# A change to a kernel

A Trainium2 kernel in raw Bass. Each change is traced through the code before it is run; then its result is given, and at the end why.

## The inputs

From the reference program:

~~~python
D_MODEL = 1024
BATCH = 1
SEQ = 512
DEPTH = 1
N_MIXERS = 2
N_META = 16
FOX_HEADS = 16
FOX_HEAD_DIM = D_MODEL // FOX_HEADS
FOX_Q_BLOCK = 128
HGRN_EXPAND = 128
HGRN_HEADS = D_MODEL // HGRN_EXPAND
HGRN_DK = HGRN_EXPAND
HGRN_DV = D_MODEL // HGRN_HEADS
HGRN_CHUNK = 64
FFN_HIDDEN = -(-8 * D_MODEL // (3 * 256)) * 256
N_FOX = (DEPTH + N_MIXERS - 1) // N_MIXERS
N_HGRN = DEPTH // N_MIXERS
EPS = 1e-6
GLA_HEADS = 4
GLA_DK = D_MODEL // 2 // GLA_HEADS
GLA_DV = D_MODEL // GLA_HEADS
GLA_GATE_RANK = 16
GLA_GATE_TAU = 16.0
GLA_CHUNK = 64
GLA_IN = 2 * GLA_HEADS * GLA_DK + GLA_HEADS * GLA_DV + GLA_GATE_RANK + GLA_HEADS * GLA_DV
MLA_HEADS = 8
MLA_NOPE = 128
MLA_ROPE = 64
MLA_V = D_MODEL // MLA_HEADS
MLA_Q_LORA = D_MODEL // 4
MLA_KV_LORA = D_MODEL // 8
MLA_IN = MLA_Q_LORA + MLA_KV_LORA + MLA_ROPE
MLA_SCALE = (MLA_NOPE + MLA_ROPE) ** -0.5
ROPE_THETA = 10000.0
Q_BLOCK = 128
MOE_GROUPS = 8
MOE_PER_GROUP = 8
MOE_EXPERTS = MOE_GROUPS * MOE_PER_GROUP
def setup_inputs(seed=0):
    out = dict(first_inputs(seed))
    for name, value in second_inputs(seed + 1).items():
        if name != "x":
            out[name + "_2"] = value
    return out
def setup_inputs(seed=0):
    import zlib
    import numpy as np
    out = dict(_drawn_inputs(seed))
    spreads = {}
    factors = {'attn_norm': 3.454, 'fox_q_norm': 5.936, 'fox_k_norm': 4.235, 'ffn_norm': 4.125}
    for name, (base, spread) in spreads.items():
        noise = np.random.default_rng([zlib.crc32(name.encode()), seed]).standard_normal(out[name].shape)
        drawn = base * np.exp(spread * noise) if base else spread * noise
        out[name] = __import__('jax').numpy.asarray(drawn.astype(out[name].dtype))
    for name, factor in factors.items():
        out[name] = (out[name] * factor).astype(out[name].dtype)
    return out
~~~

## The kernel

This version passes the check below. Parts that the changes do not touch are left out, as marked.

~~~python
from contextlib import ExitStack
import concourse.bass as bass
from concourse import mybir
F32 = mybir.dt.float32
F32R = mybir.dt.float32r
I32 = mybir.dt.int32
U32 = mybir.dt.uint32
ALU = mybir.AluOpType
ACT = mybir.ActivationFunctionType
AX = mybir.AxisListType.X
P = 128
EPS = 1e-6
# ... lines 13 to 15 left out
C = 32
# ... lines 17 to 19 left out
class Count:
    def __init__(self, eng, sem):
        self.eng, self.sem, self.n = eng, sem, 0
    def inc(self, ins):
        self.n += 1
        return ins.then_inc(self.sem, 1)
    def wait(self):
        self.eng.wait_ge(self.sem, self.n)
    def link(self, ins):
        self.inc(ins)
        self.wait()
# ... lines 31 to 33 left out
def program(nc, x, meta_tokens, attn_norm, ffn_norm, final_norm, fox_w_in, fox_b_f, fox_q_norm, fox_k_norm,
            fox_w_out, ffn_w_in, ffn_w_out, attn_norm_2, ffn_norm_2, final_norm_2, gla_w_in, gla_w_gate,
            gla_b_gate, gla_out_norm, gla_w_o, moe_w_group, moe_w_expert, moe_w1, moe_w3, moe_w2, out):
    _, SEQ, D = x.shape
    META = meta_tokens.shape[0]
    T = SEQ // P
# ... lines 40 to 55 left out
    EXPERTS = moe_w_expert.shape[2]
# ... lines 57 to 64 left out
    with ExitStack() as ctx:
        def sb(name, cols, dt=F32):
            return ctx.enter_context(nc.sbuf_tensor(name, [P, cols], dt))
        def sem(name):
            return ctx.enter_context(nc.semaphore(name))
        ps = ctx.enter_context(nc.psum_tensor("ps", [P, 8 * 512], F32))
        def bank(b, n=1):
            return ps[:, b * 512:(b + n) * 512]
# ... lines 73 to 77 left out
        xres_t = sb("xres", T * D)
        hT_t, hTr = with_halves("hT", KD * SEQ, 0, KD * SEQ)
        xn_t = sb("xn", T * D)
# ... lines 81 to 83 left out
        gainrow = sb("gainrow", D)
# ... lines 85 to 93 left out
        rstd = sb("rstd", 8)
# ... lines 95 to 103 left out
        tri, strict, ones, amask, gmask = (small(P) for _ in range(5))
# ... lines 105 to 114 left out
        xres = xres_t[:, :].rearrange("p (t d) -> p t d", t=T)
        hT = wring[:, W_SLOTS * 4096:].rearrange("p (k s) -> p k s", k=KD)
        hTh = [hTr[:, k * SEQ:(k + 1) * SEQ] for k in range(KD)]
        xn = xn_t[:, :].rearrange("p (t d) -> p t d", t=T)
# ... lines 119 to 123 left out
        at = [0]
# ... lines 125 to 196 left out
        s_row2 = sem("later_gainrow_in")
        s_cst = sem("constants_made")
        s_pool = sem("pool_self")
        s_ms = sem("mean_square_ready")
        s_pw = sem("root_taken")
        s_dve = sem("dve_self")
# ... lines 203 to 261 left out
        s_rt = sem("gla_rows_turned")
        s_rtA = sem("gla_rows_high_half")
        s_rtD = sem("gla_rows_low_half")
        s_hnrow = sem("moe_input_ready")
# ... lines 266 to 272 stand in the diff
        s_xw = sem("router_maxima")
        s_pre = sem("prefix_ready")
        s_cntc = sem("counts_out")
        s_tabs = sem("extra_blocks_counted")
# ... lines 277 to 283 left out
        s_M = sem("places_ready")
# ... lines 285 to 311 left out
        WG = gla_w_in[0].rearrange("(k p) n -> p k n", p=P)
        WGO = gla_w_o[0].rearrange("(k p) n -> p k n", p=P)
        tiles, tile_names, tile_at, tile_ready, tile_release = [], [], {}, {}, {}
# ... lines 315 to 318 left out
        def add_tile(name, cols, parts, release=None, ends=None, hold=None):
            w = len(tiles)
            slot = w % W_SLOTS
            k = max(a + n for a, n, _, _ in parts)
# ... lines 323 to 387 left out
        for name, c0, n in (("a", 2 * QK + D, 1), ("q", 0, 1), ("k", QK, 1), ("v", 2 * QK, 2), ("r", 2 * QK + D + RANK, 2)):
            for j in range(n):
# ... lines 390 to 395 left out
                parts = [(0, KD, 0, WG[:, :, c0 + j * 512:c0 + j * 512 + cols])]
# ... lines 397 to 406 left out
        NR = GROUPS + EXPERTS
# ... lines 408 to 412 left out
        def chunk_views(c):
# ... lines 414 to 418 left out
            if k is None:
                n = src.shape[1] * src.shape[2]
                return (src,) + tuple(wsplit[:, o + i * 512:o + i * 512 + n].rearrange("p (k n) -> p k n", k=src.shape[1]) for i in range(2))
# ... lines 422 to 424 left out
        def high_half(act, c):
# ... lines 426 to 442 left out
            act.copy(hi, src).then_inc(s_hi, 1)
# ... lines 444 to 458 left out
            t = c // 2
            n = 2 if t < T - 1 else 1
            return t * 2 * GH + (h + 1) * n if n == 1 else t * 2 * GH + 2 * h + c % 2 + 1
        ROW_BANKS = [(6, 7), (6, 7), (1, 2), (6, 7)]
# ... lines 463 to 468 stand in the diff
            return row_part(hTr[:, :], t, i)
        def row_low(t, i):
            return row_part(bigr[:, 12288:12288 + KD * SEQ], t, i)
        def row_bank(t, i):
# ... lines 473 to 511 left out
        R = BUNCH * C
        assert R == P and EXPERTS % BUNCH == 0
# ... lines 514 to 516 left out
        mhT = [arena[:, 256 + i * 64:256 + i * 64 + KF * C] for i in range(2)]
        place = arena[:, 384:384 + R]
        val, gate2, gate_more, vrel, vover, gates = (arena[:, 512 + i * 2 * T:512 + (i + 1) * 2 * T] for i in range(6))
# ... lines 520 to 528 left out
        def gate_inputs(g):
            at = 512 if isinstance(g, int) and g == 0 else 512 + 2 * T
# ... lines 531 to 553 left out
        ohs = rpart(T * EXPERTS, T)
        em = rpart(T * EXPERTS, T)
        rtm = rpart(T * EXPERTS, T)
        rpart(T * EXPERTS)
        iog, ioe, one64 = rpart(EXPERTS), rpart(EXPERTS), rpart(EXPERTS)
        cnt, ob, obs = (rpart(EXPERTS) for _ in range(3))
        gm8, em8 = rpart(8 * T, T), rpart(8 * T, T)
        gsel, gwt = rpart(T), rpart(T)
        gexp = rpart(T * GROUPS, T)
        esel, rk, stt, bl, q1 = (rpart(2 * T) for _ in range(5))
# ... lines 564 to 566 left out
        ohall = arena[:, 640 + T * NR:640 + T * NR + 2 * T * EXPERTS].rearrange("p (a n) -> p a n", a=2 * T)
        ohp = arena[:, 640 + T * NR + 3 * T * EXPERTS:640 + T * NR + 5 * T * EXPERTS].rearrange("p (a n) -> p a n", a=2 * T)
# ... lines 569 to 573 left out
        def _(sp):
            for t in range(T):
                sp.dma_start(xres[:, t, :], x[0, t * P:(t + 1) * P, :]).then_inc(s_x[t], 16)
# ... lines 577 to 581 left out
            for w, (slot, dmas, release) in enumerate(tiles):
# ... lines 583 to 586 left out
                elif name == "wo0":
                    sp.wait_ge(s_mB, first_of["f", 0] + 1)
                    sp.dma_start(gainrow[:, :], final_norm.rearrange("(a n) -> a n", a=1).to_broadcast([P, D])).then_inc(s_row, 16)
# ... lines 590 to 603 left out
                if w >= W_SLOTS:
                    sp.wait_ge(*tiles[w - W_SLOTS][2])
# ... lines 606 to 611 left out
                if w == 0:
                    sp.dma_start(fweights, W0[:, :, 4 * D + HEADS - C:4 * D + HEADS]).then_inc(s_wf, 16)
                if w == W_SLOTS - 1:
                    sp.dma_start(bf[:, :], fox_b_f.to_broadcast([P, HEADS])).then_inc(s_small, 16)
                    sp.dma_start(outn[:, :], gla_out_norm.to_broadcast([P, GV])).then_inc(s_small, 16)
                    sp.wait_ge(s_wz, 1)
                    for g in range(4):
                        sp.dma_start(wgate[g * C:g * C + RANK, :], gla_w_gate[0]).then_inc(s_small, 16)
# ... lines 620 to 659 left out
            for t in range(T):
                sp.wait_ge(s_fin, t + 1)
                if t < T - 1:
                    sp.dma_start(out[0, t * P:(t + 1) * P, :], xres[:, t, :]).then_inc(s_out, 16)
            for i in range(2):
                c = slice(i * (D // 2), (i + 1) * (D // 2))
                sp.wait_ge(s_fin, T + i)
                sp.dma_start(out[0, (T - 1) * P:T * P, c], xres[:, T - 1, c]).then_inc(s_out, 16)
            sp.wait_ge(s_out, 16 * (T + 1))
        @block.scalar
        def _(act):
# ... lines 671 to 689 left out
            def tp_out(n, gain):
                for k in range(KD):
                    act.wait_ge(s_tp, KD * n + (n > 0) + k + 1)
                    act.activation(hTh[k], bank(k), ACT.Copy, scale=gain[:, k:k + 1]).then_inc(s_tpA, 1)
# ... lines 694 to 715 left out
            def proj_out(tile):
                for u, (name, j, t, eng) in enumerate(unitsB):
# ... lines 718 to 720 left out
                    if eng == "A" and (name, j) == tile:
                        act.wait_ge(s_mB, u + 1)
                        if u < T:
                            act.wait_ge(s_pw, t + 2)
# ... lines 725 to 730 left out
                        else:
                            act.activation(qkvg[:, t, o:o + 512], bank(u % 8), ACT.Copy, scale=rstd[:, t:t + 1]).then_inc(s_eA, 1)
            g_at = chunk_at["g0"]
            def before_chunk(c):
# ... lines 735 to 750 left out
                if c == chunk_at["g1"] + KD - 1:
# ... lines 752 to 754 left out
                    act.activation(rsq[:, :], rsq[:, :], ACT.Exp, scale=-0.5).then_inc(s_hr, 1)
# ... lines 756 to 760 left out
            act.activation(KTm, bank(3)[:, 0:PAIRS * META], ACT.Copy, scale=kgain).then_inc(s_qkA, 1)
            def qk_out(p, i):
# ... lines 763 to 766 left out
                if i == 0:
                    act.activation(QT[p % 2], src, ACT.Copy, scale=qgain).then_inc(s_qkA, 1)
                else:
# ... lines 770 to 772 left out
                    act.activation(KT[p % 2][:, META:L], src, ACT.Copy, scale=kgain).then_inc(s_qkA, 1)
# ... lines 774 to 793 left out
            def out_high(p):
                act.wait_ge(s_prod, p + 1)
                act.copy(hTh[p], prod_o).then_inc(s_ohi, 1)
# ... lines 797 to 846 left out
            def gla_proj_out(kind):
                for u, (name, j, t, eng) in enumerate(unitsG):
                    if name == kind:
                        act.wait_ge(s_mG, u + 1)
                        if name == "q":
                            act.activation(qT[:, t, :], bank(u % 8), ACT.Copy, scale=float(GK) ** -0.5).then_inc(s_gA, 1)
# ... lines 853 to 859 left out
            def factors(h):
# ... lines 861 to 863 left out
                act.activation(Ex[0], D1, ACT.Exp, scale=1 / TAU).then_inc(s_gac, 1)
                act.activation(Ex[1], D1, ACT.Exp, scale=-1 / TAU).then_inc(s_gac, 1)
                act.activation(Ex[2], gg[:, h, :], ACT.Exp, scale=1 / TAU).then_inc(s_gac, 1)
                act.activation(Ex[3], D2, ACT.Exp, scale=1 / TAU).then_inc(s_gac, 1)
                act.activation(decay[:, h * NCH:(h + 1) * NCH].rearrange("p (c a) -> p c a", a=1),
                               gg[:, h, :].rearrange("p (c s) -> p c s", c=NCH)[:, :, CH - 1:CH],
                               ACT.Exp, scale=1 / TAU).then_inc(s_gac, 1)
            def before_gla(c):
# ... lines 872 to 879 left out
                for h, (j, k) in enumerate(HEAD_AT):
                    if c == chunk_at[f"gr{j}"] - ffn_end + k + CK_SLOTS:
                        act.wait_ge(s_gU, 2 * h + 1)
                        act.copy(kst[:, h, :, :], bank(headbank(h)).rearrange("p (t d) -> p t d", t=T)).then_inc(s_kst, 1)
# ... lines 884 to 891 left out
            def rows_out(t):
                for i in range(2):
                    act.wait_ge(s_rt, 2 * t + i + 1)
                    act.copy(row_high(t, i), row_bank(t, i)).then_inc(s_rtA, 1)
# ... lines 896 to 907 left out
            def row_squares(t):
                act.wait_ge(s_res, 29 + t)
                squares(5, t, xres[:, t, :])
            def turned_out(t):
                if t == 3:
                    act.wait_ge(s_lg, 2)
                for i in range(2):
                    act.wait_ge(s_tt, 2 * t + i + 1)
                    act.copy(tile_turned(t)[:, 4 * i:4 * i + 4, :], bank(TURN_BANKS[t % 2][i]).rearrange("p (k s) -> p k s", k=4)).then_inc(s_tc, 1)
            row_squares(0)
            row_squares(1)
            turned_out(0)
            row_squares(2)
            turned_out(1)
# ... lines 922 to 934 stand in the diff
            def xT_out(g, i, b):
                act.wait_ge(s_xTp, g * 2 + i + 1)
                act.copy(xeT[:, 4 * i:4 * i + 4, :].rearrange("p k r -> p (k r)"), bank(b)).then_inc(s_xT, 1)
            def placesT_out(g, i, b):
                act.wait_ge(s_ST, g + 1)
                act.copy(S4[i], bank(b)).then_inc(s_S4, 1)
# ... lines 941 to 945 left out
            def y_out(b, j, rows):
                act.wait_ge(s_my, b + 1)
                for n in range(2):
                    last = act.copy(rows[:, n * YG:(n + 1) * YG], bank(6 + j % 2)[n * C:(n + 1) * C, 0:YG])
                last.then_inc(s_myA, 1)
            def y_rows(b):
                return Y[b % BUNCH * C:(b % BUNCH + 1) * C, :]
# ... lines 953 to 956 left out
            def y_high(g, done, src, dst, gate):
# ... lines 958 to 960 left out
                act.activation(dst, src, ACT.Copy, scale=gate).then_inc(s_yh, 1)
# ... lines 962 to 969 left out
            for b in range(EXPERTS):
                g, r = divmod(b, BUNCH)
# ... lines 972 to 975 left out
                if b == EXPERTS - 1:
                    act.wait_ge(s_cm, 8 * (BUNCHES - 1))
                    act.wait_ge(s_gc, BUNCHES)
                    act.activation(gated_places, S4[(BUNCHES - 1) % 3].bitcast(F32), ACT.Copy, scale=gatecol[:, BUNCHES - 1:BUNCHES]).then_inc(s_S4g, 1)
# ... lines 980 to 1032 left out
        def _(pe):
# ... lines 1034 to 1224 left out
            def pv(p, half, between=None):
# ... lines 1226 to 1231 left out
                pe.matmul(bank(OB)[:, (i - 1) * P:(i + 1) * P], mv[:, p * P:(p + 1) * P], PTm[half], start=True, stop=False,
                          skip_group_check=True)
# ... lines 1234 to 1439 left out
            def state_updates(t):
                for h in range(GH):
                    for c in (2 * t, 2 * t + 1):
                        if c < NCH - 1:
                            if c >= 2:
                                pe.wait_ge(s_S2, (c - 2) * GH + (h | 1) + 1)
                            rows = slice(c % 2 * CH, (c % 2 + 1) * CH)
                            pe.matmul(ubank(h, c), kst[rows, h, t, :], gv[rows, t, h * GV:(h + 1) * GV],
                                      start=True, stop=True).then_inc(s_U, 1)
            def in_tile(t):
                for h in range(GH):
                    if t >= 2:
                        pe.wait_ge(s_go, (t - 2) * GH + (h | 1) + 1)
                    last = pe.matmul(obank(h, t), atm[:, h, t, :], gv[:, t, h * GV:(h + 1) * GV], start=(h % 2 == 0), stop=False,
                                     skip_group_check=True)
                    if t == 0:
                        last.then_inc(s_in, 1)
            def from_states(cs):
                for h in range(GH):
                    for c in cs:
                        rows = slice(c % 2 * CH, (c % 2 + 1) * CH)
                        pe.wait_ge(s_S2, (c - 1) * GH + h + 1)
                        pe.matmul(obank(h, c // 2)[rows, :], qiT[:, h, c * CH:(c + 1) * CH], St[:, h, c % 2, :],
                                  start=False, stop=(c % 2 == 1), skip_group_check=True).then_inc(s_in, 1)
# ... lines 1464 to 1477 left out
            def turned(t):
                pe.wait_ge(s_res, 28 + t + 1)
                for i in range(2):
                    wait(pe, s_tc, 2 * (t - 2) + i + 1)
                    for q in range(4):
                        k = 4 * i + q
                        last = pe.transpose(bank(TURN_BANKS[t % 2][i])[:, q * P:(q + 1) * P], xres[:, t, k * P:(k + 1) * P], ident[:, :])
                    last.then_inc(s_tt, 1)
            def logits(t):
                for k in range(KD):
                    if k % 4 == 0:
                        pe.wait_ge(s_tc, 2 * t + k // 4 + 1)
                    last = pe.matmul(bank(LOGIT_BANKS[t])[:, 0:NR], tile_turned(t)[:, k, :], rtw[:, k, :], start=(k == 0), stop=(k == KD - 1))
                last.then_inc(s_lg, 1)
            def first_pair():
                turned(0)
                turned(1)
                pe.wait_ge(s_rtg, 1)
                logits(0)
# ... lines 1497 to 1515 stand in the diff
                for t in range(T):
                    last = pe.matmul(bank(5)[:, 0:3], one_hots(g)[1][:, t, :], gate_inputs(g)[:, column(0, t), :], start=(t == 0), stop=(t == T - 1))
                last.then_inc(s_gcP, 1)
            def tokens(g, n, tiles=range(T)):
                pe.wait_ge(s_M, g * T + tiles[-1] + 1)
                for t in tiles:
                    last = pe.matmul(bank(n), one_hots(g)[1][:, t, :], xn[:, t, n * 512:(n + 1) * 512], start=(t == 0), stop=(t == T - 1))
                if t == T - 1:
                    last.then_inc(s_G, 1)
# ... lines 1525 to 1534 left out
            def gate_up(j, slot, r, ready):
                w13 = w13_slot(slot)
                o = bank(2 + j % 2)
                for k in range(KD):
# ... lines 1539 to 1541 left out
                    for i in range(4):
                        last = pe.matmul(o[i * C:(i + 1) * C, 0:2 * HG], xeT[:, k, r * C:(r + 1) * C], w[:, :, i // 2, :, i % 2],
                                         start=(k == 0), stop=(k == KD - 1), skip_group_check=True)
# ... lines 1545 to 1549 left out
            def hidden(j):
                for i in range(2):
                    r = slice(i * HG, (i + 1) * HG)
                    last = pe.matmul(bank(4)[r, 0:HG], mhid[j % 2], ident[:, r], start=True, stop=True, skip_group_check=True)
# ... lines 1554 to 1558 left out
            def down(j, slot):
                w2 = w2_slot(slot)
                for k in range(KF):
                    for n in range(4):
                        last = pe.matmul(bank(6 + j % 2)[n * C:(n + 1) * C, 0:YG], mhT[j % 2][:, k * C:(k + 1) * C], w2[:, k, n * YG:(n + 1) * YG],
                                         start=(k == 0), stop=(k == KF - 1), skip_group_check=True)
# ... lines 1565 to 1578 left out
            def by_token(i, place_rows, hi, lo, done):
                t, n = divmod(i, 2)
                v = place_rows[:, t * P:(t + 1) * P]
                pe.matmul(bank(n), v, lo[:, n * 512:(n + 1) * 512], start=True, stop=False)
                pe.matmul(bank(n), v, hi[:, n * 512:(n + 1) * 512], start=False, stop=True).then_inc(done, 1)
            def bunch_by_token(g, i):
                if i == 0:
                    pe.wait_ge(s_S4, g + 1)
# ... lines 1587 to 1601 stand in the diff
                g, r = divmod(b, BUNCH)
                more = g + 1 < BUNCHES
                if b == EXPERTS - 2:
                    pe.wait_ge(s_tabs, 1)
                    n_over = pe.value_load(ovf_i[0:1, SPILL:SPILL + 1], min_val=0, max_val=SPILL)
# ... lines 1607 to 1625 left out
                elif g == 0:
                    if b == 1:
                        expert_out(0)
                        tokens(1, 0)
                        pe.wait_ge(s_gates, 1)
                        gate_column(0)
                    elif b == 2:
                        expert_out(1)
                        tokens(1, 1)
# ... lines 1635 to 1642 left out
                elif r == 0:
                    if more:
                        wait(pe, s_add, 8 * (g - 2) + 7)
                        tokens(g + 1, 0)
# ... lines 1647 to 1719 left out
        def _(dve):
            me = Count(dve, s_dve)
            roots = Count(dve, s_ms)
            def rms_scale(dst, src, n):
                roots.inc(dve.tensor_scalar(dst, src, 1.0 / n, EPS, ALU.mult, ALU.add))
                dve.wait_ge(s_pw, roots.n)
# ... lines 1726 to 1733 left out
            def normed_tile(t, n_ss):
                dve.wait_ge(s_ss, n_ss)
                rms_scale(rstd[:, t:t + 1], ss[:, t:t + 1], D)
                dve.tensor_scalar(xn[:, t, :], xres[:, t, :], rstd[:, t:t + 1], None, ALU.mult).then_inc(s_xn, 1)
# ... lines 1738 to 1750 left out
            dve.wait_ge(s_pw, 1)
            dve.tensor_scalar(metan, metax, rstd[0:META, T:T + 1], None, ALU.mult).then_inc(s_xn, 1)
# ... lines 1753 to 1756 left out
            dve.tensor_scalar(qgain, qgain, float(HD) ** -0.5, None, ALU.mult).then_inc(s_gain, 1)
            tp_out(0, gcols[:, 0:KD])
            for t in range(T):
                dve.wait_ge(s_pw, t + 2)
                dve.tensor_scalar(diag[:, t * P:(t + 1) * P], ident[:, :], rstd[:, t:t + 1], None, ALU.mult).then_inc(s_diag, 1)
            dve.wait_ge(s_tp, KD + 1)
            dve.tensor_tensor(hTm, bank(7)[:, 0:KD * META].rearrange("p (k s) -> p k s", k=KD),
                              gcols[:, 0:KD].unsqueeze(2).to_broadcast([P, KD, META]), ALU.mult).then_inc(s_tpD, 1)
# ... lines 1765 to 1769 left out
            dve.tensor_reduce(sel[:, :], ident[:, :].rearrange("p (g n) -> p n g", g=4)[:, C - H:C, :], AX, ALU.add).then_inc(s_sel, 1)
            dve.wait_ge(s_rb, 1)
            dve.tensor_copy(rstd_of_token, bank(7)).then_inc(s_rb, 1)
            for u, (name, j, t, eng) in enumerate(unitsB):
# ... lines 1774 to 1782 left out
                elif name == "ft":
                    dve.wait_ge(s_small, 16 * 6)
                    dve.tensor_tensor(zf[0:META, T * H:], b[0:META, T * H:(T + 1) * H], bf[0:META, :], ALU.add)
                    dve.tensor_tensor(zf[:, 0:T * H].rearrange("p (t h) -> p t h", t=T), b[:, 0:T * H].rearrange("p (t h) -> p t h", t=T),
                                      bf[:, :].unsqueeze(1).to_broadcast([P, T, H]), ALU.add).then_inc(s_eD, 1)
# ... lines 1788 to 1803 left out
                else:
                    o = {"q": 0, "k": D, "v": 2 * D}[name] + j * 512
                    dve.tensor_scalar(qkvg[:, t, o:o + 512], b, rstd[:, t:t + 1], None, ALU.mult).then_inc(s_eD, 1)
                if (name, j, t) in (("q", 1, T - 1), ("g", 0, T - 1)):
                    for n in range(7) if name == "q" else range(7, 9):
                        rows = P if n < 8 else META
                        dve.wait_ge(s_sqh, n + 1)
                        dve.tensor_reduce(ssq[0:rows, n * H:(n + 1) * H], scr[n % 2][0:rows, :].rearrange("p (h d) -> p h d", h=H),
                                          AX, ALU.add).then_inc(s_rs, 1)
# ... lines 1813 to 1881 left out
            def norm_tile(n_ss, n_res):
                def norm(t):
# ... lines 1884 to 1886 left out
                    dve.tensor_scalar(xn[:, t, :], xres[:, t, :], rstd[:, t:t + 1], None, ALU.mult).then_inc(s_xn, 1)
# ... lines 1888 to 1903 left out
            def gained(t):
                dve.wait_ge(s_res, 16 + T + t + 1)
                dve.tensor_tensor(xn[:, t, :], xres[:, t, :], gainrow[:, :], ALU.mult).then_inc(s_yg, 1)
# ... lines 1907 to 1913 left out
            def second_row(t):
                dve.wait_ge(s_pw, root_at[0, t])
                dve.scalar_tensor_tensor(out=xres[:, t, :], in0=xres[:, t, :], scalar=rstd[:, t:t + 1], in1=gainrow[:, :],
                                         op0=ALU.mult, op1=ALU.mult).then_inc(s_x2, 1)
            def normed_row(t):
                dve.wait_ge(s_pw, root_at[1, t])
                dve.tensor_scalar(xn[:, t, :], xn[:, t, :], both[:, t:t + 1], None, ALU.mult).then_inc(s_xn, 1)
# ... lines 1921 to 1987 left out
            for h in range(GH):
                dve.wait_ge(s_gU, 2 * h + 2)
                dve.tensor_tensor(atm[:, h, :, :], bank(headbank(h) + 1).rearrange("p (t s) -> p t s", t=T),
                                  gmask[:, :].unsqueeze(1).to_broadcast([P, T, P]), ALU.mult).then_inc(s_atm, 1)
# ... lines 1992 to 2000 left out
            def gla_out(t, heads=range(GH)):
                dve.wait_ge(s_pw, out_root[t])
# ... lines 2003 to 2036 left out
            def moe_row(t):
                dve.wait_ge(s_row2, 16)
                dve.scalar_tensor_tensor(out=xn[:, t, :], in0=xres[:, t, :], scalar=rstd[:, t:t + 1], in1=gainrow[:, :],
                                         op0=ALU.mult, op1=ALU.mult).then_inc(s_hnrow, 1)
            def moe_scale(t):
                dve.wait_ge(s_res, 24 + T + t + 1)
                dve.wait_ge(s_ss, 17 + t + 1)
                roots.inc(dve.tensor_scalar(rstd[:, t:t + 1], ss[:, t:t + 1], 1.0 / D, EPS, ALU.mult, ALU.add))
            def moe_input(t):
                moe_scale(t)
                dve.wait_ge(s_pw, roots.n)
                moe_row(t)
            def output_added(j, t):
                dve.wait_ge(s_mO, 24 + j * T + t + 1)
                d = xres[:, t, j * 512:(j + 1) * 512]
                dve.tensor_tensor(d, d, bank(SUM_BANKS[j][t]), ALU.add).then_inc(s_res, 1)
            for t in range(T):
                output_added(0, t)
            for t in range(T - 1):
                output_added(1, t)
# ... lines 2057 to 2059 left out
            def over(v, n):
                return v.unsqueeze(1).to_broadcast([v.shape[0], n, v.shape[1]])
            def along(v, n):
                return v.unsqueeze(2).to_broadcast([v.shape[0], v.shape[1], n])
            def blocks_before(dst, v, less):
                me.link(dve.tensor_scalar(dst, v, 1.0 / C, 0.5 / C - 0.5 - less / C, ALU.mult, ALU.add))
# ... lines 2066 to 2110 stand in the diff
                    dve.wait_ge(s_E, g * T + t + 1)
                    dve.scalar_tensor_tensor(out=m[:, t, :], in0=place, scalar=v[:, column(1, t):column(1, t) + 1], in1=e0[:, t, :],
                                             op0=ALU.is_equal, op1=ALU.add).then_inc(s_M, 1)
                for t in tiles:
                    dve.tensor_scalar(e0[:, t, :], place, v[:, column(0, t):column(0, t) + 1], None, ALU.is_equal).then_inc(s_E, 1)
                    if t > tiles[0]:
                        second(t - 1)
                second(t)
            def bunch_choices(g):
# ... lines 2120 to 2122 left out
                if g:
                    me.link(dve.tensor_scalar(vrel, val, -float(R * g), None, ALU.add))
                choices(g, vrel if g else val)
            def places(g, col):
                v, g2, more = gate_sums(g)
                dve.wait_ge(s_gcP, g + 1)
                dve.tensor_scalar(first_here, v, placecol, None, ALU.is_equal).then_inc(s_gt, 1)
                dve.wait_ge(s_gt, g * 2 + 1)
                dve.tensor_tensor(gate_tmp, first_here, more, ALU.mult).then_inc(s_gt, 1)
                dve.wait_ge(s_gt, g * 2 + 2)
# ... lines 2133 to 2154 stand in the diff
            me.link(dve.tensor_tensor_scan(obe, one64, ob, 0.0, ALU.mult, ALU.add))
            me.inc(dve.tensor_copy(ovf_i[0:1, SPILL:SPILL + 1], obe[0:1, EXPERTS - 1:EXPERTS]))
            me.link(dve.tensor_tensor(obs, obe, ob, ALU.subtract))
            me.link(dve.tensor_tensor(ohp, ohall, over(obs, 2 * T), ALU.mult))
            me.link(dve.tensor_reduce(stt, ohp, AX, ALU.add))
            me.link(dve.tensor_scalar(q1, rk, C - 0.5, None, ALU.is_ge))
            me.link(dve.scalar_tensor_tensor(out=bl, in0=stt, scalar=EXPERTS - 1.0, in1=esel, op0=ALU.add, op1=ALU.subtract))
            me.link(dve.tensor_tensor(bl, bl, q1, ALU.mult))
            me.link(dve.tensor_tensor(bl, bl, esel, ALU.add))
# ... lines 2164 to 2170 stand in the diff
            me.link(dve.tensor_tensor(first_choices(gate2), by_choice(gates[:, 0:T]), by_choice(x1), ALU.mult))
            dve.tensor_tensor(first_choices(gate_more), by_choice(gates[:, 0:T]), first_choices(gate2), ALU.subtract).then_inc(s_gates, 1)
            def extra_blocks(b):
                if b == 1:
                    me.inc(dve.tensor_tensor(ovm[0:1, :, :], over(obe[0:1, :], SPILL), along(ovc[0:1, :], EXPERTS), ALU.is_lt))
                elif b == 2:
                    me.wait()
                    me.link(dve.tensor_reduce(ovf[0:1, 0:SPILL], ovm[0:1, :, :], AX, ALU.add))
# ... lines 2179 to 2184 left out
            def y_out(b, j, rows):
                dve.wait_ge(s_my, b + 1)
                for n in range(2, 4):
                    last = dve.tensor_copy(rows[:, n * YG:(n + 1) * YG], bank(6 + j % 2)[n * C:(n + 1) * C, 0:YG])
                last.then_inc(s_myD, 1)
            def y_of(b):
                if b % BUNCH == 0:
                    wait(dve, s_yl, b // BUNCH)
                y_out(b, b, Y[b % BUNCH * C:(b % BUNCH + 1) * C, :])
            def hT_out(b, j):
# ... lines 2195 to 2197 left out
                dve.tensor_copy(mhT[j % 2], bank(4)[:, 0:KF * C]).then_inc(s_mhTe, 1)
# ... lines 2199 to 2206 left out
            def added(i, ready, at, done):
                t, n = divmod(i, 2)
                d = xres[:, t, n * 512:(n + 1) * 512]
                dve.wait_ge(ready, at + 1)
# ... lines 2211 to 2215 left out
            for b in range(EXPERTS):
                g, r = divmod(b, BUNCH)
# ... lines 2218 to 2279 left out
            dve.wait_ge(s_row2, 32)
            def finish(t):
                dve.wait_ge(s_pw, roots.n)
# ... lines 2283 to 2298 left out
        def _(pool):
# ... lines 2300 to 2348 left out
            def masked_rows(p):
                for i in range(T):
                    pool.wait_ge(s_cb[p % 2][i], 16 * (p // 2 + 1))
                    own = cb[p % 2][i][:, :, KEYS[i] - P:KEYS[i]]
                    pool.tensor_tensor(own, own, amask[:, :].unsqueeze(1).to_broadcast([P, 2, P]), ALU.add).then_inc(s_cbm, 1)
# ... lines 2354 to 2364 left out
            pool.tensor_tensor(mk, mk, rsq[0:META, 8 * H:9 * H].unsqueeze(2).to_broadcast([META, H, HD]), ALU.mult).then_inc(s_kam, 1)
# ... lines 2366 to 2382 left out
            for t in range(T):
                root(both[:, t:t + 1])
                root(rstd[:, t:t + 1])
# ... lines 2386 to 2392 left out
            for h in range(GH):
                low_halves(ends[h - 1] if h else ffn_end + CK_SLOTS, ends[h])
                if h == 0:
                    pool.wait_ge(s_x2, T)
                    pool.dma_start(gainrow[:, :], ffn_norm_2.to_broadcast([P, D])).then_inc(s_row2, 16)
# ... lines 2398 to 2404 left out
            def gate_gained(t):
                pool.wait_ge(s_er, T + t + 1)
                v = gr[:, t, :].rearrange("p (h n) -> p h n", h=GH)
                pool.tensor_tensor(v, v, outn[:, :].unsqueeze(1).to_broadcast([P, GH, GV]), ALU.mult).then_inc(s_gr, 1)
# ... lines 2409 to 2417 left out
            pool.tensor_tensor(rtw, rtw, rgain.unsqueeze(2).to_broadcast([P, KD, NR]), ALU.mult).then_inc(s_rtg, 1)
            small = dict(base=0, allow_small_or_imprecise_dtypes=True)
            me.inc(pool.iota(iog, pattern=[[1, GROUPS], [0, PER]], channel_multiplier=0, **small))
            me.inc(pool.iota(ioe, pattern=[[1, EXPERTS]], channel_multiplier=0, **small))
            me.inc(pool.iota(place, pattern=[[1, R]], channel_multiplier=0, **small))
            me.inc(pool.iota(placecol, pattern=[[0, 1]], channel_multiplier=1, **small))
# ... lines 2424 to 2429 stand in the diff
_INS = ['x', 'meta_tokens', 'attn_norm', 'ffn_norm', 'final_norm', 'fox_w_in', 'fox_b_f', 'fox_q_norm', 'fox_k_norm',
        'fox_w_out', 'ffn_w_in', 'ffn_w_out', 'attn_norm_2', 'ffn_norm_2', 'final_norm_2', 'gla_w_in_2',
        'gla_w_gate_2', 'gla_b_gate_2', 'gla_out_norm_2', 'gla_w_o_2', 'moe_w_group_2', 'moe_w_expert_2',
        'moe_w1_2', 'moe_w3_2', 'moe_w2_2']
def kernel(**inputs):
# ... lines 2435 to 2440 left out
    for name in _INS:
        a = _np.ascontiguousarray(inputs[name])
        arrays[f"in_{name}_dram"] = a
        args.append(nc.dram_tensor(f"in_{name}_dram", a.shape, _mybir.dt.from_np(a.dtype), kind="ExternalInput").ap())
    args.append(nc.dram_tensor("out_0_dram", inputs["x"].shape, _mybir.dt.float32, kind="ExternalOutput").ap())
# ... lines 2446 to 2448 left out
~~~

## The check

Each version is built for the chip and then run in the instruction-level simulator with its race detector on. The run must end, and the outputs must be finite and agree with the reference within bounds. A version can fail by a data race, a semaphore race, a deadlock, NaN or inf, wrong values, a read of memory that it has not written, or a refusal by the build. The simulator fills memory that was never written with NaN and refuses most reads of bytes that still belong to an earlier tile.

## Change 1, to the kernel above

~~~diff
--- before.py
+++ after.py
@@ -266,7 +266,7 @@
         s_tt = sem("tile_turned")
         s_tc = sem("turned_tile_out")
         s_rtg = sem("router_weights_scaled")
-        s_rte = sem("router_exp")
+        s_rte = sem("last_row_scaled_then_router_exp")
         s_lg = sem("router_logits_by_token")
         s_oh = sem("one_hots_ready")
         s_gates = sem("gates_ready")
@@ -463,6 +463,7 @@
         SUM_BANKS = [(4, 5, 3, 0), (1, 2, 6, 7)]
         TURN_BANKS = [(0, 3), (4, 5)]
         LOGIT_BANKS = SUM_BANKS[1]
+        ROOTS_AHEAD_OF_ROUTER = 1 + 6 * T
         def row_part(v, t, i):
             return v.rearrange("p (k s) -> p k s", k=KD)[:, 4 * i:4 * i + 4, t * P:(t + 1) * P]
         def row_high(t, i):
@@ -922,13 +923,15 @@
             turned_out(2)
             row_squares(3)
             turned_out(3)
+            act.wait_ge(s_pw, ROOTS_AHEAD_OF_ROUTER)
+            act.activation(xn[:, T - 1, :], xres[:, T - 1, :], ACT.Copy, scale=rstd[:, T - 1:T]).then_inc(s_rte, 1)
             act.wait_ge(s_xw, 1)
             for t in range(T):
                 act.activation(gexp[:, t, :], lg[:, t, 0:GROUPS], ACT.Exp, bias=xw[:, t:t + 1],
                                accum_out=gwt[:, t:t + 1]).then_inc(s_rte, 1)
             act.activation(xw[:, T:2 * T], xw[:, T:2 * T], ACT.Exp).then_inc(s_rte, 1)
-            act.wait_ge(s_pre, 2)
-            act.copy(cnt, bank(LOGIT_BANKS[1])[:, 2 * EXPERTS:3 * EXPERTS]).then_inc(s_cntc, 1)
+            act.wait_ge(s_M, T)
+            act.copy(cnt, bank(LOGIT_BANKS[2])[:, EXPERTS:2 * EXPERTS]).then_inc(s_cntc, 1)
             def tokens_out(g, n):
                 act.wait_ge(s_G, g * 2 + n + 1)
                 act.copy(G[:, n * 512:(n + 1) * 512], bank(n)).then_inc(s_Ge, 1)
@@ -1497,19 +1500,19 @@
                 logits(1)
                 turned(2)
             out_projection(first_pair)
-            def added_up(p, parts):
+            def added_up(p, parts, start, stop):
                 for i, (m, v, at) in enumerate(parts):
                     n = v.shape[1]
                     last = pe.matmul(bank(LOGIT_BANKS[p])[:, at * EXPERTS:(at + n) * EXPERTS].rearrange("p (t n) -> p t n", t=n), m[:, :], v,
-                                     start=(i == 0 and at == 0), stop=(i == len(parts) - 1), skip_group_check=True)
+                                     start=(start and i == 0), stop=(stop and i == len(parts) - 1), skip_group_check=True)
                 return last
             def again(t, n):
                 return ohs[:, t, :].unsqueeze(1).to_broadcast([P, n, EXPERTS])
             pe.wait_ge(s_oh, 1)
-            added_up(0, [(strict, ohs[:, 0:2, :], 0), (ones, ohs[:, 0:1, :], 1)]).then_inc(s_pre, 1)
+            added_up(0, [(strict, ohs[:, 0:2, :], 0), (ones, ohs[:, 0:1, :], 1)], True, True).then_inc(s_pre, 1)
             logits(2)
             turned(3)
-            added_up(1, [(ones, again(0, 3), 0), (ones, again(1, 3), 0)])
+            added_up(1, [(ones, ohs[:, 0:1, :], 0), (ones, ohs[:, 1:2, :], 0)], True, False)
             logits(3)
             def gate_column(g):
                 pe.wait_ge(s_M, T * g + T)
@@ -1587,15 +1590,20 @@
                     pe.wait_ge(s_yl, g + 1)
                 wait(pe, s_add, 8 * g + i - 1)
                 by_token(i, S4[g % 3], Yhi, Ylo, s_cm)
-            pe.wait_ge(s_hnrow, T)
-            tokens(0, 0, range(0, 2))
             pe.wait_ge(s_oh, 2)
-            added_up(1, [(ones, again(2, 2), 1), (strict, ohs[:, 2:4, :], 0), (ones, ohs[:, 3:4, :], 2)]).then_inc(s_pre, 1)
-            tokens(0, 1, range(0, 2))
-            tokens(0, 0, range(2, 4))
-            tokens(0, 1, range(2, 4))
+            added_up(1, [(strict, ohs[:, 2:3, :], 0)], False, True).then_inc(s_pre, 1)
+            added_up(2, [(ones, again(0, 2), 0), (ones, again(1, 2), 0), (ones, again(2, 2), 0)], True, False)
+            pe.wait_ge(s_hnrow, 2)
+            tokens(0, 0, (0, 1))
+            pe.wait_ge(s_oh, 3)
+            added_up(2, [(strict, ohs[:, 3:4, :], 0), (ones, ohs[:, 3:4, :], 1)], False, True).then_inc(s_pre, 1)
+            tokens(0, 1, (0, 1))
+            for t in (2, 3):
+                pe.wait_ge(s_hnrow, t + 1)
+                tokens(0, 0, (t,))
+                tokens(0, 1, (t,))
+            pe.wait_ge(s_cntc, 1)
             placesT(0, 6)
-            pe.wait_ge(s_cntc, 1)
             xT(0, 0, 5)
             xT(0, 1, 7)
             for b in range(EXPERTS):
@@ -2066,45 +2074,51 @@
                 me.link(dve.tensor_scalar(dst, dst, 1.5 * 2 ** 23, None, ALU.add))
                 me.link(dve.tensor_scalar(dst, dst, -1.5 * 2 ** 23, None, ALU.add))
             dve.wait_ge(s_cst, 2)
-            def picks(p):
-                ts = slice(2 * p, 2 * p + 2)
-                four = slice(4 * p, 4 * p + 4)
-                for t in (2 * p, 2 * p + 1):
+            def picks(tiles):
+                a, n = tiles[0], len(tiles)
+                ts = slice(a, a + n)
+                for t in tiles:
                     dve.wait_ge(s_lg, t + 1)
                     me.inc(dve.tensor_scalar(lg[:, t, :], bank(LOGIT_BANKS[t])[:, 0:NR], rstd[:, t:t + 1], None, ALU.mult))
                 me.wait()
-                for t in (2 * p, 2 * p + 1):
+                for t in tiles:
                     me.inc(dve.max(gm8[:, t, :], lg[:, t, 0:GROUPS]))
                 me.wait()
-                for t in (2 * p, 2 * p + 1):
+                for t in tiles:
                     me.inc(dve.max_index(gi_u[:, t * 8:t * 8 + 8], gm8[:, t, :], lg[:, t, 0:GROUPS]))
                 me.wait()
                 me.link(dve.tensor_copy(gsel[:, ts], gi_u[:, :].rearrange("p (t n) -> p t n", t=T)[:, ts, 0]))
-                me.link(dve.tensor_tensor(rtm[:, ts, :], over(iog, 2), along(gsel[:, ts], EXPERTS), ALU.not_equal))
+                me.link(dve.tensor_tensor(rtm[:, ts, :], over(iog, n), along(gsel[:, ts], EXPERTS), ALU.not_equal))
                 me.link(dve.scalar_tensor_tensor(out=em[:, ts, :], in0=rtm[:, ts, :], scalar=NEG, in1=lg[:, ts, GROUPS:NR],
                                                  op0=ALU.mult, op1=ALU.add))
-                for t in (2 * p, 2 * p + 1):
+                for t in tiles:
                     me.inc(dve.max(em8[:, t, :], em[:, t, :]))
                 me.wait()
-                for t in (2 * p, 2 * p + 1):
+                for t in tiles:
                     me.inc(dve.max_index(ei_u[:, t * 8:t * 8 + 8], em8[:, t, :], em[:, t, :]))
                 me.wait()
                 picked = ei_u[:, :].rearrange("p (t n) -> p n t", t=T)[:, 0:2, ts]
-                me.link(dve.tensor_tensor(ohall[:, four, :].rearrange("p (k t) n -> p k t n", k=2),
-                                          ioe.unsqueeze(1).unsqueeze(1).to_broadcast([P, 2, 2, EXPERTS]),
-                                          picked.unsqueeze(3).to_broadcast([P, 2, 2, EXPERTS]), ALU.is_equal))
-                dve.tensor_tensor(ohs[:, ts, :], ohall[:, 4 * p:4 * p + 2, :], ohall[:, 4 * p + 2:4 * p + 4, :], ALU.add).then_inc(s_oh, 1)
-                me.inc(dve.tensor_copy(esel[:, four].rearrange("p (k t) -> p k t", k=2), picked))
-            def ranks(p):
-                four = slice(4 * p, 4 * p + 4)
-                dve.wait_ge(s_pre, p + 1)
-                me.link(dve.tensor_tensor(ohp[:, four, :].rearrange("p (k t) n -> p k (t n)", k=2),
-                                          ohall[:, four, :].rearrange("p (k t) n -> p k (t n)", k=2),
-                                          over(bank(LOGIT_BANKS[p])[:, 0:2 * EXPERTS], 2), ALU.mult))
-                me.link(dve.tensor_reduce(rk[:, four], ohp[:, four, :], AX, ALU.add))
-                me.inc(dve.tensor_scalar(q1[:, four], rk[:, four], C - 0.5, 2.0 * C * EXPERTS, ALU.is_ge, ALU.mult))
-                me.link(dve.scalar_tensor_tensor(out=val[:, four], in0=esel[:, four], scalar=float(C), in1=rk[:, four], op0=ALU.mult, op1=ALU.add))
-                me.link(dve.tensor_tensor(val[:, four], val[:, four], q1[:, four], ALU.add))
+                chosen = of_tiles(ohall, tiles)
+                me.link(dve.tensor_tensor(chosen, ioe.unsqueeze(1).unsqueeze(1).to_broadcast([P, 2, n, EXPERTS]),
+                                          picked.unsqueeze(3).to_broadcast([P, 2, n, EXPERTS]), ALU.is_equal))
+                dve.tensor_tensor(ohs[:, ts, :], chosen[:, 0, :, :], chosen[:, 1, :, :], ALU.add).then_inc(s_oh, 1)
+                me.inc(dve.tensor_copy(of_tiles(esel, tiles), picked))
+            def of_tiles(v, tiles):
+                p, i = divmod(tiles[0], 2)
+                four = v[:, 4 * p:4 * p + 4]
+                four = four.rearrange("p (k t) n -> p k t n", k=2) if len(v.shape) == 3 else four.rearrange("p (k t) -> p k t", k=2)
+                return four[:, :, i:i + len(tiles)]
+            def ranks(tiles, b, prefixes):
+                n = len(tiles)
+                r, q, w = of_tiles(rk, tiles), of_tiles(q1, tiles), of_tiles(val, tiles)
+                before = bank(LOGIT_BANKS[b])[:, 0:n * EXPERTS].rearrange("p (t n) -> p t n", t=n)
+                dve.wait_ge(s_pre, prefixes)
+                me.link(dve.tensor_tensor(of_tiles(ohp, tiles), of_tiles(ohall, tiles),
+                                          before.unsqueeze(1).to_broadcast([P, 2, n, EXPERTS]), ALU.mult))
+                me.link(dve.tensor_reduce(r, of_tiles(ohp, tiles), AX, ALU.add))
+                me.inc(dve.tensor_scalar(q, r, C - 0.5, 2.0 * C * EXPERTS, ALU.is_ge, ALU.mult))
+                me.link(dve.scalar_tensor_tensor(out=w, in0=of_tiles(esel, tiles), scalar=float(C), in1=r, op0=ALU.mult, op1=ALU.add))
+                me.link(dve.tensor_tensor(w, w, q, ALU.add))
             def choices(g, v, tiles=range(T)):
                 e0, m = one_hots(g)
                 def second(t):
@@ -2133,22 +2147,24 @@
                 dve.tensor_tensor(col, gate_tmp, g2, ALU.add).then_inc(s_gc, 1)
             def bunch_places(g):
                 places(g, gatecol[:, g:g + 1])
-            for p in range(2):
-                picks(p)
-                if p == 0:
-                    output_added(1, T - 1)
-                ranks(p)
-                if p == 0:
-                    moe_scale(T - 1)
-                choices(0, val, range(2 * p, 2 * p + 2))
-                if p == 0:
-                    dve.wait_ge(s_pw, roots.n)
-                    moe_row(T - 1)
+            picks((0, 1))
+            output_added(1, T - 1)
+            ranks((0, 1), 0, 1)
+            moe_scale(T - 1)
+            assert roots.n == ROOTS_AHEAD_OF_ROUTER
+            choices(0, val, (0, 1))
+            picks((2,))
+            dve.wait_ge(s_pw, ROOTS_AHEAD_OF_ROUTER)
+            picks((3,))
             me.inc(dve.memset(one64, 1.0))
             x1 = xw[:, T:2 * T]
             me.inc(dve.tensor_scalar(xw[:, 0:T], gm8[:, :, 0], -1.0, None, ALU.mult))
             me.wait()
             dve.tensor_tensor(x1, em8[:, :, 1], em8[:, :, 0], ALU.subtract).then_inc(s_xw, 1)
+            ranks((2,), 1, 2)
+            choices(0, val, (2,))
+            ranks((3,), 2, 3)
+            choices(0, val, (3,))
             dve.wait_ge(s_cntc, 1)
             blocks_before(ob, cnt, 1)
             me.link(dve.tensor_scalar(ob, ob, 0.0, None, ALU.max))
@@ -2164,7 +2180,7 @@
             me.link(dve.scalar_tensor_tensor(out=vover, in0=bl, scalar=float(C), in1=rk, op0=ALU.mult, op1=ALU.add))
             me.inc(dve.tensor_scalar(vover, vover, -float(C * EXPERTS), None, ALU.add))
             bunch_choices(1)
-            dve.wait_ge(s_rte, T + 1)
+            dve.wait_ge(s_rte, T + 2)
             me.link(dve.tensor_scalar(gsel, x1, 1.0, None, ALU.add))
             me.link(dve.tensor_tensor(gsel, gsel, gwt, ALU.mult))
             me.link(dve.reciprocal(gates[:, 0:T], gsel))
@@ -2424,6 +2440,9 @@
             me.link(pool.iota(ovc, pattern=[[1, SPILL]], channel_multiplier=0, **small))
             pool.tensor_scalar(ovc, ovc, 0.5, None, ALU.add).then_inc(s_cst, 1)
             row_roots()
+            pool.wait_ge(s_row2, 16)
+            pool.wait_ge(s_rte, 1)
+            pool.tensor_tensor(xn[:, T - 1, :], xn[:, T - 1, :], gainrow[:, :], ALU.mult).then_inc(s_hnrow, 1)
             pool.wait_ge(s_hnrow, T)
             pool.dma_start(gainrow[:, :], final_norm_2.rearrange("(a n) -> a n", a=1).to_broadcast([P, D])).then_inc(s_row2, 16)
             row_roots()
~~~

### Trace

**Step 1. The hunks.**
- `s_rte` gets a new label.
- `ROOTS_AHEAD_OF_ROUTER = 1 + 6 * T` is new, 25 for T=4.
- ACT writes `xn[:, 3, :]` from `xres` and `rstd`, incrementing `s_rte`. The `cnt` copy moves from bank 2 columns 128:192 to bank 6 columns 64:128, and its wait from `s_pre` 2 to `s_M` 4.
- PE: `added_up` takes explicit start and stop. Bank 2 holds only tile 2's prefix.
- PE: bank 6 gets tile 3's prefix and the totals. The token order changes, and the `s_cntc` wait moves ahead of `placesT(0, 6)`.
- DVE: `picks`, `ranks` and `choices` run over tiles (0,1), (2,), (3,). `moe_row(T - 1)` leaves DVE.
- DVE waits `s_rte` T+2.
- Pool multiplies `xn[:, 3, :]` by `gainrow` and increments `s_hnrow`.

**Step 2. Is 25 the right root count?** The build asserts `roots.n == ROOTS_AHEAD_OF_ROUTER`. Printed parts suggest meta plus T for the first norm (5), T for the second (9), `both` and `rstd` per tile (17), one per tile through `out_root[t]` (21), and T from `moe_scale` (25). Some call sites are left out, but the pieces add to 25. The old code waited for `roots.n` after the same `moe_scale(T - 1)`, so a matching constant leaves the value of that wait unchanged.

**Step 3. ACT's new write.** `act.wait_ge(s_pw, ROOTS_AHEAD_OF_ROUTER)` follows Pool's root of `rstd[:, 3]`. That root follows DVE's `moe_scale(3)`. `xres[:, 3, :]` is final at `s_res` 32, which `row_squares(3)` already awaited on ACT through `act.wait_ge(s_res, 29 + t)`. A Copy with a [P,1] scale is the form that `tp_out` uses, and the Trainium skill's ScalarE page allows such a pointer. Operands are ordered.

**Step 4. Pool's multiply.** It waits `s_row2` 16 (the gain row loaded) and `s_rte` 1. Only ACT increments `s_rte`, and the first increment is the Copy. Both inputs and the output are in SBUF, legal for Pool. Could the next DMA overwrite `gainrow` under a reader? `pool.wait_ge(s_hnrow, T)` still precedes it, and four increments include Pool's own multiply and DVE's three rows.

**Step 5. Can `s_hnrow` be met by the wrong engine?** DVE gives 1 to 3 and Pool gives the fourth. Pool's comes after ACT's Copy, after root 25, after `moe_scale(3)`. The call sites for tiles 0 to 2 are in left-out lines 2057 to 2059, ahead of the picks. `picks((0, 1))` then waits on DVE's own later counts before `moe_scale(3)` issues. So PE's waits of 2, 3 and 4 name tiles 1, 2 and 3 uniquely.

**Step 6. `s_rte` total.** ACT gives 1 for the Copy, 4 for the group Exps and 1 for the last Exp: 6 = T+2. DVE's final wait matches.

**Step 7. Bank 2.** `LOGIT_BANKS` is (1, 2, 6, 7). PE waits `s_oh` 1, after `picks((0, 1))` has read banks 1 and 2. `added_up(1, ..., True, False)` writes columns 0:64: start on `ohs` 0, accumulate `ohs` 1. `logits(2)` and `logits(3)` go to banks 6 and 7, and `turned(3)` to 4 and 5, so no other start clears bank 2's bits. After `s_oh` 2, strict times `ohs[:, 2:3, :]` accumulates without start and gives `s_pre` 2. The sum is tiles 0 and 1 plus the earlier tokens of tile 2, as a rank needs.

**Step 8. Bank 6.** `picks((2,))` reads its logits before `s_oh` 2, and only then does `added_up(2, ..., True, False)` start. n=2 gives out [P,2,64] at columns 0:128, and `again(t, 2)` matches. The start is only on the first part, which covers both halves, so later parts add. After `s_oh` 3, strict tile 3 adds at 0:64 and ones at 64:128, giving `s_pre` 3. Columns 64:128 are all four tiles' counts, which is what ACT copies.

**Step 9. Does ACT collide with DVE in bank 6, or with PE?** The PSUM page warns that two engines in one bank and quadrant collide, reads included. DVE reads 0:64 in `ranks((3,), 2, 3)`. ACT waits `s_M` 4, which `choices(0, val, (3,))` reaches only after that rank's linked chain. PE's later write in `placesT(0, 6)` stands behind `pe.wait_ge(s_cntc, 1)`. That one wait covers both readers.

**Step 10. Other banks.** `tokens(0, 1, ...)` writes bank 1; its wait on `s_M` 2 follows the `ranks((0, 1), 0, 1)` read. Bank 0 was last read by `turned_out(2)`, and `logits(2)` waited `s_tc` 6. `xT(0, 1, 7)` follows `s_oh` 3, so bank 7's logits have been read. Bank 2 is next used by `gate_up`, after `s_cntc`, hence after `ranks((2,))`.

**Step 11. Token groups.** Bank 0 sees t=0,1 then 2 then 3; bank 1 likewise. Start falls on t=0 and stop on t=3, with separate banks between interleaved pieces. The `added_up(2)` that splits them starts in bank 6. `s_G` becomes 1 after bank 0's last and 2 after bank 1's, as `tokens_out` expects.

**Step 12. View shapes.** `of_tiles(ohall, (3,))`: p=1, i=1, rows 4:8 as [P,2,2,64], then [P,2,1,64], rows 5 and 7, matching the old order k then t. On `esel`, [P,2,1] agrees with `picked`. In `ranks` the product has three free dims, as the old one-hot compare had, and a single PSUM input. The reduce drops the innermost dim to [P,2,n]. `before` is [P,n,64] broadcast over k. `of_tiles` is defined before the first call, though after `picks`.

**Step 13. DVE's own dependencies.** `ranks` uses `me.link` for each producer, and the `q` increment is covered by the next link. The `esel` copy counts in `me`, so the link on the `ohp` product waits for it. `dve.wait_ge(s_pw, ROOTS_AHEAD_OF_ROUTER)` precedes `picks((3,))`, which reads `rstd[:, 3]`. For (3,), `second(3)` waits `s_E` 4, given by its own compare.

**Step 14. Deadlock walk.** `picks((0, 1))` needs `s_lg` 2, from `first_pair`. `output_added(1, 3)` then gives `s_res` 32, freeing `turned(3)` and `row_squares(3)`. `moe_scale(3)` needs `s_ss` 21, which ACT gives before `turned_out(3)`. PE gives `s_lg` 3 and 4 before waiting `s_oh` 2. `picks((2,))` meets it; root 25 comes from the `row_roots()` just ahead of Pool's new waits. `picks((3,))` gives `s_oh` 3, PE gives `s_pre` 3, DVE gives `s_M` 4, ACT gives `s_cntc`. PE's `s_hnrow` 4 needs ACT's Copy, which ACT runs before waiting `s_xw`. No cycle is found.

**Step 15. Weighing.** No fault was found. The riskiest new access is ACT's read of bank 6 beside DVE's rank read and PE's reuse, closed by `act.wait_ge(s_M, T)` and the moved `pe.wait_ge(s_cntc, 1)`. The remaining doubt is the asserted count and left-out users of `xn[:, 3, :]`. The version is expected to pass.

Verdict before the run: it passes the check (chance of passing: 88 in 100).

### Result

The version passed the check. It also gave the right result on a Trainium2 chip.

## Why change 1 passed

A near version failed with a data race:

~~~text
RaceCondition: Single-core race (core 0)
READ(rstd) without proper synchronization with prior op WRITE(rstd) which is Pool instruction #453, but this READ is only synchronized with Pool instructions through #452.
Prior Instruction I-16005 :  PL TensorTensor wait:S[mean_square_ready]>=25 out=[dt.float32@rstd_set+3:[[8, 128], [1, 1]]] in=[dt.float32@rstd_set+3:[[8, 128], [1, 1]], dt.float32@half_set:[[8, 128], [1, 1]]] op=AluOpType.pow  update:S[root_taken]++1
[cut]
~~~

From that version to this one:

~~~diff
--- before.py
+++ after.py
@@ -931,5 +931,5 @@
                                accum_out=gwt[:, t:t + 1]).then_inc(s_rte, 1)
             act.activation(xw[:, T:2 * T], xw[:, T:2 * T], ACT.Exp).then_inc(s_rte, 1)
-            act.wait_ge(s_pre, 3)
+            act.wait_ge(s_M, T)
             act.copy(cnt, bank(LOGIT_BANKS[2])[:, EXPERTS:2 * EXPERTS]).then_inc(s_cntc, 1)
             def tokens_out(g, n):
@@ -2155,4 +2155,5 @@
             choices(0, val, (0, 1))
             picks((2,))
+            dve.wait_ge(s_pw, ROOTS_AHEAD_OF_ROUTER)
             picks((3,))
             me.inc(dve.memset(one64, 1.0))
~~~

The change leaves two reads of `rstd[:, 3]` to be ordered after Pool's root, on two engines. `moe_scale(T - 1)` has DVE write mean square plus EPS there, and Pool then takes the root in place. ACT waits `s_pw` 25 before its Copy. On DVE the old wait stood in the `if p == 0:` branch, ahead of `moe_row(T - 1)`. With that row moved to ACT and Pool, DVE still scales tile 3's logits by `rstd[:, t:t + 1]` in `picks`, and `dve.wait_ge(s_pw, ROOTS_AHEAD_OF_ROUTER)` before `picks((3,))` keeps that read behind the root.

The near version lacks this line. The prior write in its message is Pool's `pow` on `rstd_set+3`, instruction #453, which waits `mean_square_ready` 25 and increments `root_taken`; the reader is ordered only through #452. The message is cut before it names the reader: likely it is DVE's `picks((3,))`, since ACT keeps its own wait.

The deciding rule comes from the message: a read must be synchronized with the prior write. DVE's own program order says nothing about a Pool write, and the architecture page says the engines synchronize only through semaphores.

The trace in hindsight. The forecast was right. Step 13 decided it, pairing the DVE wait with the `rstd[:, 3]` read; step 3 closed ACT's side. Step 15 ranked bank 6 as riskiest, while the only message shown concerns `rstd`.

One step has false words. Step 11: "The `added_up(2)` that splits them starts in bank 6". The call between the two `tokens` calls passes `False, True`, so it only accumulates; the starting call precedes both.

The recounts hold: 25 roots, `s_rte` 6, `s_ss` 21, `s_res` 32, `s_tc` 6. Steps 2, 5 and 14 rested on left-out call sites and helper bodies. The pass settles the asserted 25, and the message agrees with it; the pass also leaves no race reported on `xn[:, 3, :]`.

To carry over. When a row's work moves from one engine to others, list every remaining read on the old engine of the value it waited for, here `rstd[:, 3]` in `picks((3,))`, and check that a wait on the in-place root still stands before it.
